# A change to a kernel

A Trainium2 kernel in Tile. Each change is traced through the code before it is run; then its result is given, and at the end why.

## The inputs

From the reference program:

~~~python
D_MODEL = 1024
BATCH = 1
SEQ = 256
DEPTH = 2
CHUNK = 64
EPS = 1e-6
LRU_WIDTH = D_MODEL
LRU_BLOCKS = 16
LRU_BLOCK_DIM = LRU_WIDTH // LRU_BLOCKS
LRU_CONV = 4
LRU_C = 8.0
RET_QK_DIM = 256
RET_V_DIM = 512
RET_HEADS = D_MODEL // RET_QK_DIM
RET_QK = RET_HEADS * RET_QK_DIM
RET_V = RET_HEADS * RET_V_DIM
ROPE_BASE = 10000.0
SC_WIDTH = D_MODEL
SC_CONV = 3
D_FF = 2816
SPLIT_SIZES = (LRU_WIDTH, LRU_WIDTH, RET_QK, RET_QK, RET_V, RET_V,
               SC_WIDTH, SC_WIDTH, SC_WIDTH, 3 * D_MODEL)
MIX_IN = sum(SPLIT_SIZES)
DEPTH_2 = 1
HEAD_DIM = 64
N_HEADS_A = 8
N_KV_A = 2
GROUP_A = N_HEADS_A // N_KV_A
WINDOW_A = 128
N_HEADS_B = 8
DILATED_PATTERNS = ((128, 1), (512, 4), (2048, 16))
WIDTH_A = N_HEADS_A * HEAD_DIM
WIDTH_B = N_HEADS_B * HEAD_DIM
D_MIX = WIDTH_A + WIDTH_B
KV_WIDTH_A = N_KV_A * HEAD_DIM
D_IN_PROJ = WIDTH_A + 2 * KV_WIDTH_A + 3 * WIDTH_B
N_BIAS_HEADS = N_HEADS_A + N_HEADS_B
NUM_BUCKETS = 32
MAX_DISTANCE = 1024
D_FF_2 = 4 * D_MODEL
def setup_inputs(seed=0):
    out = dict(first_inputs(seed))
    for name, value in second_inputs(seed + 1).items():
        if name != "x":
            out[name + "_2"] = value
    return out
def setup_inputs(seed=0):
    import zlib
    import numpy as np
    out = dict(_drawn_inputs(seed))
    spreads = {}
    factors = {'lru_b_a': 8.0,
     'lru_b_x': 8.0,
     'ffn2_pre_g': 3.499,
     'ffn2_post_g': 4.916,
     'g_pre_mix_2': 3.913,
     'sink_a_2': 8.0,
     'g_out_a_2': 33.301,
     'g_out_b_2': 34.359,
     'g_post_mix_2': 17.157,
     'g_pre_mlp_2': 20.73,
     'g_post_mlp_2': 26.655,
     'b_ple_gate_2': 38.738,
     'g_post_ple_2': 36.418}
    for name, (base, spread) in spreads.items():
        noise = np.random.default_rng([zlib.crc32(name.encode()), seed]).standard_normal(out[name].shape)
        drawn = base * np.exp(spread * noise) if base else spread * noise
        out[name] = __import__('jax').numpy.asarray(drawn.astype(out[name].dtype))
    for name, factor in factors.items():
        out[name] = (out[name] * factor).astype(out[name].dtype)
    return out
~~~

## The kernel

This version passes the check below.

~~~python
import math
from contextlib import ExitStack
import numpy as np
import concourse.bass as bass
import concourse.tile as tile
from concourse import mybir
from concourse._compat import with_exitstack
from concourse.masks import make_identity
F32 = mybir.dt.float32
F32R = mybir.dt.float32r
I32 = mybir.dt.int32
AF = mybir.ActivationFunctionType
ALU = mybir.AluOpType
AX = mybir.AxisListType
P = 128
D = 1024
S = 256
L = 2
DFF = 2816
EPS = 1e-6
NG = 334
NEG = -1e30
CONV = 2
WR = 6
WG = 8
WL0 = 6
WL1 = 7
WS0 = 8
WS1 = 12
NRAW = 3
NW = 5
NGN = 3
NB4 = 12
NB2 = 6
WH = 6
WU = 9
WM = 12
WT = 6
GAINS = (
    ["ffn1_pre_g", "ffn1_post_g", "mix_pre_g", "mix_post_g", "ffn2_pre_g", "ffn2_post_g"],
    ["g_pre_mix_2", "g_post_mix_2", "g_pre_mlp_2", "g_post_mlp_2", "g_post_ple_2", "b_ple_gate_2"],
)
GROW = {}
for _l in range(L):
    for _n in GAINS[0]:
        GROW[_n, _l] = len(GROW)
for _n in GAINS[1]:
    GROW[_n, 0] = len(GROW)
GROW["g_out_2", 0] = len(GROW)
@with_exitstack
def build(ctx: ExitStack, tc: tile.TileContext, a: dict, plan: list, stop=None):
    nc = tc.nc
    V, A, G, T = nc.vector, nc.scalar, nc.gpsimd, nc.tensor
    def pool(name, bufs, **kw):
        return ctx.enter_context(tc.tile_pool(name=name, bufs=bufs, **kw))
    const = pool("const", 1)
    rawp = pool("raw", NRAW)
    wp = pool("w", NW)
    gp = pool("g", NGN)
    b4p = pool("b4", NB4)
    b2p = pool("b2", NB2)
    sm = pool("sm", 6)
    psO = pool("pso", 2, space=bass.MemoryType.PSUM)
    psC = pool("psc", 2, space=bass.MemoryType.PSUM)
    psT = pool("pst", 2, space=bass.MemoryType.PSUM)
    dram = pool("dram", 1, space=bass.MemoryType.DRAM)
    ident = const.tile([P, P], F32, name="ident")
    make_identity(nc, ident)
    mhalf = const.tile([P, 1], F32, name="mhalf")
    G.memset(mhalf, -0.5)
    junk = const.tile([P, D], mybir.dt.bfloat16, name="junk")
    x = [const.tile([P, D], F32, name=f"x{t}") for t in range(2)]
    uh = [const.tile([P, 8, P], F32R, name=f"uh{t}") for t in range(2)]
    ul = [const.tile([P, 8, P], F32R, name=f"ul{t}") for t in range(2)]
    r2 = [None, None]
    count = [0]
    pend = []
    tail = [None]
    def b4(name, dt=F32):
        return b4p.tile([P, D], dt, tag="b4", name=name)
    def b2(name, dt=F32):
        return b2p.tile([P, 512], dt, tag="b2", name=name)
    def small(name, n=1):
        return sm.tile([P, n], F32, tag=f"sm{n}", name=name)
    def tpbank(name="tp"):
        return psT.tile([P, 512], F32, tag="tp", name=name)
    def convert(wh, wl, raw, sl):
        A.copy(wh[:, sl], raw[:, sl])
        V.tensor_tensor(wl[:, sl], raw[:, sl], wh[:, sl].bitcast(F32), ALU.subtract)
    def load(rec, parts):
        gi = len(plan)
        plan.append(rec)
        raw = rawp.tile([P, 2048], F32, tag="raw", name=f"raw{gi}")
        wh = wp.tile([P, 2048], F32R, tag="wh", name=f"wh{gi}")
        wl = wp.tile([P, 2048], F32R, tag="wl", name=f"wl{gi}")
        step = 2048 // parts
        for h in range(0, 2048, step):
            tail[0] = nc.sync.dma_start(raw[:, h:h + step], a["wts"][gi, :, h:h + step])
        return raw, wh, wl
    def fetch(dst, src):
        with tc.issue_after(tail[0].ins if hasattr(tail[0], "ins") else tail[0]):
            nc.sync.dma_start(dst, src)
    ready = {}
    def grp(*rec):
        n = rec[-1]
        if rec in ready:
            raw, wh, wl = ready.pop(rec)
        else:
            raw, wh, wl = load(rec, 1)
            step = 2048 // CONV
            for h in range(0, 2048, step):
                convert(wh, wl, raw, slice(h, h + step))
        return wh.rearrange("p (k n) -> p k n", n=n), wl.rearrange("p (k n) -> p k n", n=n)
    def mm3(ps, xh, xl, wh, wl, first, last):
        T.matmul(ps, xh, wh, start=first, stop=False)
        T.matmul(ps, xh, wl, start=False, stop=False)
        T.matmul(ps, xl, wh, start=False, stop=last)
        count[0] += 1
        while pend and pend[0][0] <= count[0]:
            pend.pop(0)[1]()
    def later(n, fn):
        due = count[0] + n
        i = len(pend)
        while i and pend[i - 1][0] > due:
            i -= 1
        pend.insert(i, (due, fn))
    def flush():
        while pend:
            pend.pop(0)[1]()
    def gain(name, l=0):
        g = gp.tile([P, D], F32, tag="gain", name=f"gain_{name}_{l}")
        fetch(g, a["gains"][GROW[name, l]].partition_broadcast(P))
        return g
    def rstd(src, mul, n):
        ss = small("ss")
        A.activation(junk[:, :n], src, AF.Square, accum_out=ss)
        return inv_rms(ss, mul, n)
    def inv_rms(ss, mul, n):
        ms = small("ms")
        G.tensor_scalar(ms, ss, mul / n, mul * EPS, ALU.mult, ALU.add)
        r = small("r")
        G.tensor_tensor(r, ms, mhalf, ALU.pow)
        return r
    def split(hi, lo, src):
        A.copy(hi, src)
        V.tensor_tensor(lo, src, hi.bitcast(F32), ALU.subtract)
    def transp(src, n, cb, wait=0):
        def bank(b):
            m = min(4, n - b)
            tp = tpbank().rearrange("p (j n) -> p j n", n=P)
            for j in range(m):
                T.transpose(tp[:, j, :], src[:, (b + j) * P:(b + j + 1) * P], ident)
            cb(b, m, tp[:, :m, :])
        for b in range(0, n, 4):
            if wait:
                later(wait + b // 4, lambda b=b: bank(b))
            else:
                bank(b)
    def tr_split(hi, lo, src, n, wait=0):
        transp(src, n, lambda b, m, tp: split(hi[:, b:b + m, :], lo[:, b:b + m, :], tp), wait)
    def pre_boundary(gpost, gpre):
        xg = []
        for t in range(2):
            g = b4(f"xg{t}")
            V.tensor_tensor(g, x[t], gpre, ALU.mult)
            xg.append(g)
        V.tensor_tensor(gpre, gpre, gpost, ALU.mult)
        return xg, gpre
    def boundary(t, o, gpost, mul, pre, wait=0):
        if pre is not None:
            xg, gg = pre
            u = b4(f"u{t}")
            V.tensor_tensor(u, o, gg, ALU.mult)
        t1 = b4(f"t1_{t}")
        V.tensor_tensor(t1, o, gpost, ALU.mult)
        r = rstd(o, mul, D)
        if pre is not None:
            V.scalar_tensor_tensor(u, u, r, xg[t], ALU.mult, ALU.add)
            tr_split(uh[t], ul[t], u, 8, wait)
        V.scalar_tensor_tensor(x[t], t1, r, x[t], ALU.mult, ALU.add)
        if pre is not None:
            r2[t] = rstd(x[t], 1.0, D)
    def win(name, l, c0, n=512):
        kn = 2048 // n
        return [grp(name, l, k, kn, c0, n) for k in range(0, 8, kn)]
    def wout(name, l, k0, nk):
        return [grp(name, l, k, 2, 0, D) for k in range(k0, k0 + nk, 2)]
    def proj(gs, t, n=512, n0=0, nn=None):
        nn = n if nn is None else nn
        ps = psC.tile([P, 512], F32, tag="c", name="c")[:, :nn]
        kn = 2048 // n
        for k in range(8):
            wh, wl = gs[k // kn]
            sl = slice(n0, n0 + nn)
            mm3(ps, uh[t][:, k, :], ul[t][:, k, :], wh[:, k % kn, sl], wl[:, k % kn, sl], k == 0, k == 7)
        return ps
    def new_o():
        return [psO.tile([P, D], F32, tag="o", name=f"o{t}") for t in range(2)]
    def acc_out(o, gs, xh, xl, first, last):
        for gi, (wh, wl) in enumerate(gs):
            for j in range(2):
                k = 2 * gi + j
                for n in range(2):
                    sl = slice(n * 512, n * 512 + 512)
                    mm3(o[:, sl], xh[:, k, :], xl[:, k, :], wh[:, j, sl], wl[:, j, sl],
                        first and k == 0, last and k == 2 * len(gs) - 1)
    def hl(name):
        hh = b4(name + "h", F32R).rearrange("p (t k n) -> p t k n", t=2, n=P)
        ll = b4(name + "l", F32R).rearrange("p (t k n) -> p t k n", t=2, n=P)
        return hh, ll
    def ffn(l, w, gpost, gpre):
        o = new_o()
        hs = {}
        widths = [512] * 5 + [256]
        def gate(c, t, gs, sil):
            n = widths[c]
            ps = proj(gs, t, n)
            sil[t] = b2("sil")[:, :n]
            A.activation(sil[t], ps, AF.Silu, scale=r2[t])
        def up(c, t, gs, sil):
            n = widths[c]
            ps = proj(gs, t, n)
            V.scalar_tensor_tensor(sil[t], ps, r2[t], sil[t], ALU.mult, ALU.mult)
            tr_split(hs[c][0][:, t], hs[c][1][:, t], sil[t], n // P, WH)
        def out(c, gs, t):
            acc_out(o[t], gs, hs[c][0][:, t], hs[c][1][:, t], c == 0, c == 5)
        def wo(c):
            return wout(w + "_w_out", l, c * 4, widths[c] // P)
        for c in range(6):
            n = widths[c]
            hs[c] = hl(f"h{c}")
            sil = [None, None]
            g_gs = win(w + "_w_in", l, c * 512, n)
            if c == 0:
                gate(c, 0, g_gs, sil)
                u_gs = win(w + "_w_in", l, DFF + c * 512, n)
                up(c, 0, u_gs, sil)
                gate(c, 1, g_gs, sil)
                up(c, 1, u_gs, sil)
            else:
                for t in range(2):
                    gate(c, t, g_gs, sil)
                u_gs = win(w + "_w_in", l, DFF + c * 512, n)
                for t in range(2):
                    up(c, t, u_gs, sil)
            if c >= 2:
                gs = wo(c - 2)
                for t in range(2):
                    out(c - 2, gs, t)
        g4, g5 = wo(4), wo(5)
        gpo = gain(*gpost)
        pre = pre_boundary(gpo, gain(*gpre))
        for t in range(2):
            out(4, g4, t)
            out(5, g5, t)
            boundary(t, o[t], gpo, 4.0, pre, WU)
    cst = const.tile([P, L, 12, 8], F32, name="cst")
    CW, CB, BA, BX, LAM, SW = 0, 4, 5, 6, 7, 8
    cos = const.tile([P, 2, P], F32, name="cos")
    sin = const.tile([P, 2, P], F32, name="sin")
    nsp = const.tile([P, L, 8], F32, name="nsp")
    psp = const.tile([P, L, 8], F32, name="psp")
    def prep():
        fetch(cst, a["cst"])
        posi = const.tile([P, 2], I32, name="posi")
        fetch(posi, a["positions"])
        posf = const.tile([P, 2], F32, name="posf")
        V.tensor_copy(posf, posi)
        ang = b2("ang")[:, :256].rearrange("p (t f) -> p t f", f=P)
        invf = b2("invf")[:, :P]
        fetch(invf, a["invf"].partition_broadcast(P))
        for t in range(2):
            V.tensor_scalar(ang[:, t, :], invf, posf[:, t:t + 1], None, ALU.mult)
        kk = b2("kk").rearrange("p (a t f) -> p a t f", a=2, f=P)
        kh, kl = kk[:, 0], kk[:, 1]
        magic = 12582912.0
        V.tensor_scalar(kl, ang, 1.0 / (2 * math.pi), magic, ALU.mult, ALU.add)
        V.tensor_scalar(kl, kl, magic, None, ALU.subtract)
        V.tensor_scalar(kh, kl, 1.0 / 2048.0, magic, ALU.mult, ALU.add)
        V.tensor_scalar(kh, kh, magic, 2048.0, ALU.subtract, ALU.mult)
        V.tensor_tensor(kl, kl, kh, ALU.subtract)
        rest = 2 * math.pi
        for i in range(4):
            e = math.floor(math.log2(rest))
            q = 2.0 ** (e - 11)
            c = math.floor(rest / q) * q
            rest -= c
            for k in (kh, kl):
                V.scalar_tensor_tensor(ang, k, -c, ang, ALU.mult, ALU.add)
        lim = 3.1415925
        V.tensor_scalar(ang, ang, lim, -lim, ALU.min, ALU.max)
        A.activation(sin, ang, AF.Sin)
        A.activation(ang, ang, AF.Abs)
        hpi = const.tile([P, 1], F32, name="hpi")
        G.memset(hpi, math.pi / 2)
        A.activation(cos, ang, AF.Sin, bias=hpi, scale=-1.0)
        lam = cst[:, :, LAM, :]
        e = const.tile([P, L, 8], F32, name="lse")
        z = const.tile([P, L, 8], F32, name="lsz")
        z2 = const.tile([P, L, 8], F32, name="lsz2")
        A.activation(e, lam, AF.Abs)
        A.activation(e, e, AF.Exp, scale=-1.0)
        V.tensor_scalar(z, e, 2.0, None, ALU.add)
        V.reciprocal(z, z)
        V.tensor_tensor(z, z, e, ALU.mult)
        V.tensor_tensor(z2, z, z, ALU.mult)
        V.memset(e, 1.0 / 17.0)
        for n in (15, 13, 11, 9, 7, 5, 3, 1):
            V.tensor_tensor(e, e, z2, ALU.mult)
            V.tensor_scalar(e, e, 1.0 / n, None, ALU.add)
        V.tensor_tensor(e, e, z, ALU.mult)
        V.tensor_scalar(z, lam, -1.0, 0.0, ALU.mult, ALU.max)
        V.scalar_tensor_tensor(e, e, 2.0, z, ALU.mult, ALU.add)
        V.tensor_scalar(psp, e, 8.0, None, ALU.mult)
        V.tensor_scalar(nsp, e, -8.0, None, ALU.mult)
    def mixer(l, gpost, gpre):
        W = "w_mix_in"
        def chunk_tok(c0, n, cb):
            gs = [win(W, l, c0 + 512 * c) for c in range(n)]
            for t in range(2):
                for c in range(n):
                    cb(c, t, proj(gs[c], t))
        def chunks(c0, n, cb):
            for c in range(n):
                gs = win(W, l, c0 + 512 * c)
                for t in range(2):
                    cb(c, t, proj(gs, t))
        def ch(tile_):
            return tile_.rearrange("p (k s) -> p k s", s=S)
        def to_ch(dst, tmp, t):
            def cb(b, m, tp):
                A.copy(dst[:, b:b + m, t * P:(t + 1) * P], tp)
            transp(tmp, 4, cb, WT)
        xa = [None, None]
        def xa_cb(c, t, ps):
            if xa[c] is None:
                xa[c] = ch(b4(f"xa{c}"))
            tmp = b2("xat")
            A.activation(tmp, ps, AF.Copy, scale=r2[t])
            to_ch(xa[c], tmp, t)
        wab = gp.tile([P, 2, 8, 64], F32, tag="gain", name="wab")
        fetch(wab, a["wab"][l])
        chunk_tok(0, 2, xa_cb)
        def col(row, k):
            return cst[:, l, row, k:k + 1]
        lru = []
        ya = [None, None]
        def lru_half(c):
            xt = xa[c]
            xc = ch(b4(f"xc{c}"))
            for j in range(4):
                k = 4 * c + j
                A.activation(xc[:, j, :], xt[:, j, :], AF.Identity, bias=col(CB, k), scale=col(CW + 3, k))
                for s in range(1, 4):
                    V.scalar_tensor_tensor(xc[:, j, s:], xt[:, j, :S - s], col(CW + 3 - s, k), xc[:, j, s:],
                                           ALU.mult, ALU.add)
            rr, ii = ch(b4(f"rr{c}")), ch(b4(f"ii{c}"))
            for g, (dst, brow) in enumerate(((rr, BA), (ii, BX))):
                for j0 in range(0, 4, 2):
                    ps = tpbank().rearrange("p (j s) -> p j s", s=S)
                    for j in range(2):
                        for b in (0, 64):
                            T.matmul(ps[b:b + 64, j, :], wab[b:b + 64, g, 4 * c + j0 + j, :], xc[b:b + 64, j0 + j, :],
                                     start=True, stop=True)
                    for j in range(2):
                        A.activation(dst[:, j0 + j, :], ps[:, j, :], AF.Sigmoid, bias=col(brow, 4 * c + j0 + j))
            V.tensor_tensor(ii, ii, xc, ALU.mult)
            aa, tt = ch(b4(f"aa{c}")), ch(b4(f"tt{c}"))
            for j in range(4):
                k = 4 * c + j
                A.activation(aa[:, j, :], rr[:, j, :], AF.Exp, scale=nsp[:, l, k:k + 1])
                A.activation(tt[:, j, :], rr[:, j, :], AF.Tanh, scale=psp[:, l, k:k + 1])
            V.tensor_tensor(rr, aa, aa, ALU.mult)
            V.scalar_tensor_tensor(tt, rr, 1.0, tt, ALU.add, ALU.mult)
            A.activation(tt, tt, AF.Sqrt)
            V.tensor_tensor(tt, tt, ii, ALU.mult)
            V.memset(aa[:, :, 0:1], 0.0)
            V.tensor_tensor_scan(rr.rearrange("p k s -> p (k s)"), aa.rearrange("p k s -> p (k s)"),
                                 tt.rearrange("p k s -> p (k s)"), 0.0, ALU.mult, ALU.add)
            V.tensor_tensor(rr, rr, ya[c], ALU.mult)
            h, lo = ch(b4(f"lh{c}", F32R)), ch(b4(f"ll{c}", F32R))
            split(h, lo, rr)
            lru.append((h, lo))
        def ya_cb(c, t, ps):
            if ya[c] is None:
                ya[c] = ch(b4(f"ya{c}"))
            tmp = b2("yat")
            A.activation(tmp, ps, AF.Gelu_apprx_tanh, scale=r2[t])
            to_ch(ya[c], tmp, t)
        chunks(1024, 2, ya_cb)
        later(WL0, lambda: lru_half(0))
        later(WL1, lambda: lru_half(1))
        pt = [None, None]
        for c in range(2):
            scs = [None, None]
            gs = win(W, l, 9216 + 512 * c)
            for t in range(2):
                scs[t] = b2("scs")
                A.activation(scs[t], proj(gs, t), AF.Copy, scale=r2[t])
            pt[c] = ch(b4(f"pt{c}"))
            gs = win(W, l, 10240 + 512 * c)
            for t in range(2):
                V.scalar_tensor_tensor(scs[t], proj(gs, t), r2[t], scs[t], ALU.mult, ALU.mult)
                to_ch(pt[c], scs[t], t)
        sco = []
        for c in range(2):
            z = ch(b4(f"z{c}"))
            for j in range(4):
                k = 4 * c + j
                A.activation(z[:, j, :], pt[c][:, j, :], AF.Copy, scale=col(SW + 2, k))
                for s in range(1, 3):
                    V.scalar_tensor_tensor(z[:, j, s:], pt[c][:, j, :S - s], col(SW + 2 - s, k), z[:, j, s:],
                                           ALU.mult, ALU.add)
            gs = win(W, l, 8192 + 512 * c)
            h, lo = ch(b4(f"sh{c}", F32R)), ch(b4(f"sl{c}", F32R))
            for t in range(2):
                tmp = b2("sbt")
                A.activation(tmp, proj(gs, t), AF.Copy, scale=r2[t])
                def cb(b, m, tp, z=z, h=h, lo=lo, sl=slice(t * P, (t + 1) * P)):
                    V.tensor_tensor(z[:, :, sl], tp, z[:, :, sl], ALU.mult)
                    split(h[:, :, sl], lo[:, :, sl], z[:, :, sl])
                transp(tmp, 4, cb, WT)
            sco.append((h, lo))
        acc = [None, None]
        def branch(name, parts):
            o = new_o()
            for c in range(2):
                gs = wout(name, l, 4 * c, 4)
                for t in range(2):
                    sl = slice(t * P, (t + 1) * P)
                    acc_out(o[t], gs, parts[c][0][:, :, sl], parts[c][1][:, :, sl], c == 0, c == 1)
            return o
        def gate_first(o):
            def cb(c, t, ps):
                if acc[t] is None:
                    acc[t] = b4(f"acc{t}")
                sg = b2("sg")
                A.activation(sg, ps, AF.Sigmoid, scale=r2[t])
                sl = slice(512 * c, 512 * c + 512)
                V.tensor_tensor(acc[t][:, sl], o[t][:, sl], sg, ALU.mult)
            return cb
        def gate_add(o):
            def cb(c, t, ps):
                sg = b2("sg")
                A.activation(sg, ps, AF.Sigmoid, scale=r2[t])
                sl = slice(512 * c, 512 * c + 512)
                V.tensor_tensor(sg, o[t][:, sl], sg, ALU.mult)
                V.tensor_tensor(acc[t][:, sl], acc[t][:, sl], sg, ALU.add)
            return cb
        o = branch("w_lru_out", lru)
        chunks(11264, 2, gate_first(o))
        o = branch("w_sc_out", sco)
        chunks(13312, 2, gate_add(o))
        qT, kT = [None, None], [None, None]
        def rope_cb(dst):
            def cb(c, t, ps):
                if dst[c] is None:
                    dst[c] = ch(b4("qkh", F32R)), ch(b4("qkl", F32R))
                pv = ps.rearrange("p (e f) -> p e f", f=P)
                av, bv = b2("ra"), b2("rb")
                cb_ = cos[:, t:t + 1, :].to_broadcast([P, 4, P])
                sb_ = sin[:, t:t + 1, :].to_broadcast([P, 4, P])
                V.scalar_tensor_tensor(av.rearrange("p (e f) -> p e f", f=P), pv, r2[t], cb_, ALU.mult, ALU.mult)
                V.scalar_tensor_tensor(bv.rearrange("p (e f) -> p e f", f=P), pv, r2[t], sb_, ALU.mult, ALU.mult)
                a4 = av.rearrange("p (h e f) -> p h e f", e=2, f=P)
                b4_ = bv.rearrange("p (h e f) -> p h e f", e=2, f=P)
                V.tensor_tensor(a4[:, :, 0, :], a4[:, :, 0, :], b4_[:, :, 1, :], ALU.subtract)
                V.tensor_tensor(a4[:, :, 1, :], a4[:, :, 1, :], b4_[:, :, 0, :], ALU.add)
                sl = slice(t * P, (t + 1) * P)
                transp(av, 4, lambda b, m, tp: split(dst[c][0][:, :, sl], dst[c][1][:, :, sl], tp), WT)
            return cb
        dec = []
        for h2 in range(2):
            d = gp.tile([P, 2, 384], F32, tag="gain", name=f"dec{h2}")
            fetch(d, a["dec"][:, 2 * h2:2 * h2 + 2, :])
            dec.append(d)
        chunks(2048, 2, rope_cb(qT))
        chunks(3072, 2, rope_cb(kT))
        sc = []
        def scores(h2):
            st = b4(f"s{h2}")[:, :768].rearrange("p (h n) -> p h n", n=384)
            for hh in range(2):
                ps = tpbank("sp")
                for jt, (c0, i0) in enumerate(((0, 0), (256, P))):
                    for e in range(2):
                        for p_, (i, j) in enumerate(((0, 0), (0, 1), (1, 0))):
                            T.matmul(ps[:, c0:c0 + S - i0], kT[h2][i][:, 2 * hh + e, jt * P:(jt + 1) * P],
                                     qT[h2][j][:, 2 * hh + e, i0:], start=e + p_ == 0, stop=e == 1 and p_ == 2)
                V.tensor_tensor(st[:, hh, :], ps[:, :384], dec[h2][:, hh, :], ALU.mult)
            sc.append(st)
        later(WS0, lambda: scores(0))
        later(WS1, lambda: scores(1))
        vv = {}
        def v_cb(c, t, ps):
            if c % 2 == 0:
                vv[t, c // 2] = [b4("v", F32R).rearrange("p (h n) -> p h n", n=512) for _ in range(2)]
            vh, vl = [v[:, c % 2, :] for v in vv[t, c // 2]]
            A.activation(vh, ps, AF.Copy, scale=r2[t])
            V.scalar_tensor_tensor(vl, ps, r2[t], vh.bitcast(F32), ALU.mult, ALU.subtract)
        def v_pair(h2):
            chunks(4096 + 1024 * h2, 2, lambda c, t, ps: v_cb(c + 2 * h2, t, ps))
        rets = []
        def ret_head(h):
            rh, rl = hl(f"ret{h}")
            gs = win(W, l, 6144 + 512 * h)
            st = [b2("st", F32R)[:, :384] for _ in range(2)]
            split(st[0], st[1], sc[h // 2][:, h % 2, :])
            for t in range(2):
                sg = b2("sg")
                A.activation(sg, proj(gs, t), AF.Silu, scale=r2[t])
                ps = tpbank("av")
                prods = [(st[i][:, (j + t) * P:(j + t + 1) * P], vv[j, h // 2][k][:, h % 2, :])
                         for j in range(t + 1) for i, k in ((0, 0), (0, 1), (1, 0))]
                for n, (lhs, rhs) in enumerate(prods):
                    T.matmul(ps, lhs, rhs, start=n == 0, stop=n == len(prods) - 1)
                r = rstd(ps, 1.0, 512)
                V.scalar_tensor_tensor(sg, ps, r, sg, ALU.mult, ALU.mult)
                tr_split(rh[:, t], rl[:, t], sg, 4, WR)
            rets.append((rh, rl))
        o = new_o()
        def ret_out(h):
            gs = wout("w_ret_out", l, 4 * h, 4)
            for t in range(2):
                acc_out(o[t], gs, rets[h][0][:, t], rets[h][1][:, t], h == 0, h == 3)
        v_pair(0)
        ret_head(0)
        ret_head(1)
        ret_out(0)
        v_pair(1)
        ret_head(2)
        ret_out(1)
        ret_head(3)
        ret_out(2)
        ret_out(3)
        mix = [None, None]
        cbg = gate_add(o)
        def gb_cb(c, t, ps):
            if mix[t] is None:
                mix[t] = (b4(f"mh{t}", F32R).rearrange("p (k n) -> p k n", n=P),
                          b4(f"ml{t}", F32R).rearrange("p (k n) -> p k n", n=P))
            cbg(c, t, ps)
            tr_split(mix[t][0][:, 4 * c:4 * c + 4, :], mix[t][1][:, 4 * c:4 * c + 4, :],
                     acc[t][:, 512 * c:512 * c + 512], 4, WG)
        chunk_tok(12288, 2, gb_cb)
        gs = wout("w_mix_out", l, 0, 8)
        gpo = gain(*gpost)
        pre = pre_boundary(gpo, gain(*gpre))
        o = new_o()
        for t in range(2):
            acc_out(o[t], gs, mix[t][0], mix[t][1], True, True)
            boundary(t, o[t], gpo, 1.0, pre, WM)
    class Done(Exception):
        pass
    def mark(name):
        if stop == name:
            raise Done
    def bias_prep():
        tab = const.tile([33, 16], F32, name="tab")
        fetch(tab[:32, :], a["rel_bias_table_2"])
        V.memset(tab[32:33, :], 1.0)
        row = dram.tile([16, 512], F32, name="row")
        for i in range(2):
            oh = b2("oh")[:33, :]
            fetch(oh, a["onehot"][i])
            ps = tpbank("bps")[:8, :]
            T.matmul(ps, tab[:, 8 * i:8 * i + 8], oh, start=True, stop=True)
            rs = b2("rs")[:8, :]
            V.tensor_copy(rs, ps)
            fetch(row[8 * i:8 * i + 8, :], rs)
        return row
    def block2(row):
        W = "w_in_2"
        row_t, row_o = row.tensor, row.offset
        def tb(h0):
            t_ = gp.tile([P, 2, 384], F32, tag="gain", name="tb")
            fetch(t_, bass.AP(row_t, row_o + h0 * 512 + 1, [[1, P], [2048, 2], [1, 384]]))
            return t_
        sink = const.tile([P, 8], F32, name="sink")
        fetch(sink, a["sink_a_2"][0].partition_broadcast(P))
        def chT(name):
            return b4(name).rearrange("p (k s) -> p k s", s=S)
        def qk_cb(dst, t, ps):
            tmp = b2("qkt")
            A.activation(tmp, ps, AF.Copy, scale=r2[t])
            transp(tmp, 4, lambda b, m, tp: A.copy(dst[:, :, t * P:(t + 1) * P], tp), WT)
        kva = b4("kva").rearrange("p (a t n) -> p a t n", a=4, t=2)
        ka = kva[:, 0].rearrange("p t n -> p (t n)")
        va = kva[:, 1]
        def kva_cb(t, ps):
            tmp = b2("kvt")
            A.activation(tmp[:, :P], ps[:, :P], AF.Copy, scale=r2[t])
            A.activation(va[:, t, :], ps[:, P:2 * P], AF.Copy, scale=r2[t])
            transp(tmp, 1, lambda b, m, tp: A.copy(ka[:, t * P:(t + 1) * P], tp[:, 0, :]), WT)
        sk = sink.rearrange("p (e i) -> p i e", e=2)
        class Attn:
            def __init__(self, is_b):
                self.is_b = is_b
                self.den = sm.tile([P, 4, 2, 2], F32, tag="den", name="den", bufs=2)
                self.mx = sm.tile([P, 4, 2, 2], F32, tag="mx", name="mx", bufs=2)
                self.raw = b4("pvs")
                self.s = {}
            def probs(self, i, q, kk):
                tbl = tb((8 if self.is_b else 0) + i)
                ps = psO.tile([P, D], F32, tag="o", name="sp").rearrange("p (e t j) -> p e t j", e=2, t=2)
                for t in range(2):
                    for e in range(2):
                        T.matmul(ps[:, e, t, :], q[64 * e:64 * e + 64, i, t * P:(t + 1) * P],
                                 kk[64 * e:64 * e + 64, :], start=True, stop=True)
                s = self.s[i] = b4("s").rearrange("p (e t j) -> p e t j", e=2, t=2)
                for e in range(2):
                    tv = bass.AP(tbl.tensor, tbl.offset + 384 * e + 255, [tbl.ap[0], [P, 2], [-1, S]])
                    V.scalar_tensor_tensor(s[:, e], ps[:, e], 0.125, tv, ALU.mult, ALU.add)
                m = self.mx[:, i]
                V.tensor_reduce(m, s, axis=AX.X, op=ALU.max)
                if not self.is_b:
                    V.tensor_tensor(m, m, sk[:, i, :].unsqueeze(2).to_broadcast([P, 2, 2]), ALU.max)
                nm = small("nm", 4).rearrange("p (e t) -> p e t", e=2)
                V.tensor_scalar(nm, m, -1.0, None, ALU.mult)
                for t in range(2):
                    for e in range(2):
                        A.activation(s[:, e, t, :], s[:, e, t, :], AF.Exp, bias=nm[:, e, t:t + 1],
                                     accum_out=self.den[:, i, e, t:t + 1])
            def values(self, i, vt):
                s = self.s.pop(i)
                pts = []
                for t in range(2):
                    tp = tpbank().rearrange("p (e j n) -> p e j n", e=2, j=2)
                    for e in range(2):
                        for j in range(2):
                            T.transpose(tp[:, e, j, :], s[:, e, t, j * P:(j + 1) * P], ident)
                    pt = b2("pt").rearrange("p (e j n) -> p e j n", e=2, j=2)
                    if t == 0:
                        V.tensor_copy(pt, tp)
                    else:
                        A.copy(pt, tp)
                    pts.append(pt)
                pv = tpbank("pv")[:, :256].rearrange("p (t e d) -> p t e d", t=2, e=2)
                for t in range(2):
                    for e in range(2):
                        for j in range(2):
                            T.matmul(pv[:, t, e, :], pts[t][:, e, j, :], vt(j, 4 * e + i), start=j == 0, stop=j == 1)
                A.copy(self.raw.rearrange("p (t e i d) -> p t e i d", t=2, e=2, i=4)[:, :, :, i, :], pv)
            def finish(self):
                den = self.den
                if not self.is_b:
                    es = small("es", 16).rearrange("p (i e t) -> p i e t", e=2, t=2)
                    V.tensor_tensor(es, sk.unsqueeze(3).to_broadcast([P, 4, 2, 2]), self.mx, ALU.subtract)
                    A.activation(es, es, AF.Exp)
                    V.tensor_tensor(den, den, es, ALU.add)
                V.reciprocal(den, den)
                hi, lo = hl("ao")
                raw = self.raw.rearrange("p (t n) -> p t n", t=2)
                for t in range(2):
                    out = raw[:, t]
                    ov = out.rearrange("p (e i d) -> p e i d", e=2, d=64)
                    rd = den[:, :, :, t].rearrange("p i e -> p e i").unsqueeze(3).to_broadcast([P, 2, 4, 64])
                    V.tensor_tensor(ov, ov, rd, ALU.mult)
                    r = rstd(out, 1.0, 512)
                    g0 = 512 if self.is_b else 0
                    V.scalar_tensor_tensor(out, out, r, goa[:, g0:g0 + 512], ALU.mult, ALU.mult)
                    tr_split(hi[:, t], lo[:, t], out, 4)
                return hi, lo
        qa, qb, kb = chT("qa"), chT("qb"), chT("kb")
        vb = b4("vb").rearrange("p (t n) -> p t n", t=2)
        gq = win(W, 0, 0)
        gk = win(W, 0, 512, 256)
        for t in range(2):
            qk_cb(qa, t, proj(gq, t))
            kva_cb(t, proj(gk, t, 256))
        flush()
        goa = gain("g_out_2")
        at_a = Attn(False)
        va_of = lambda j, h: va[:, j, 64 * (h // 4):64 * (h // 4) + 64]
        vb_of = lambda j, h: vb[:, j, 64 * h:64 * h + 64]
        at_a.probs(0, qa, ka)
        at_a.probs(1, qa, ka)
        at_a.values(0, va_of)
        at_a.probs(2, qa, ka)
        at_a.values(1, va_of)
        at_a.probs(3, qa, ka)
        at_a.values(2, va_of)
        at_a.values(3, va_of)
        oa_ = at_a.finish()
        gq = win(W, 0, 768)
        for t in range(2):
            qk_cb(qb, t, proj(gq, t))
        gk = win(W, 0, 1280)
        for t in range(2):
            qk_cb(kb, t, proj(gk, t))
        flush()
        at_b = Attn(True)
        at_b.probs(0, qb, kb[:, 0, :])
        at_b.probs(1, qb, kb[:, 1, :])
        gv = win(W, 0, 1792)
        for t in range(2):
            A.activation(vb[:, t, :], proj(gv, t), AF.Copy, scale=r2[t])
        at_b.values(0, vb_of)
        at_b.probs(2, qb, kb[:, 2, :])
        at_b.values(1, vb_of)
        at_b.probs(3, qb, kb[:, 3, :])
        at_b.values(2, vb_of)
        at_b.values(3, vb_of)
        ob_ = at_b.finish()
        praw = b4("praw")[:, :512].rearrange("p (k s) -> p k s", s=S)
        fetch(praw, a["pT"])
        ph, pl = b2("ph", F32R).rearrange("p (k s) -> p k s", s=S), b2("pl", F32R).rearrange("p (k s) -> p k s", s=S)
        split(ph, pl, praw)
        o = new_o()
        gsa = wout("w_o_2", 0, 0, 4)
        acc_out(o[0], gsa, oa_[0][:, 0], oa_[1][:, 0], True, False)
        ple = [b4(f"ple{t}") for t in range(2)]
        wh, wl = grp("w_ple_proj_2", 0, 0, 2, 0, D)
        for t in range(2):
            for c in range(2):
                ps = psC.tile([P, 512], F32, tag="c", name="c")
                sl, st = slice(512 * c, 512 * c + 512), slice(t * P, (t + 1) * P)
                for k in range(2):
                    mm3(ps, ph[:, k, st], pl[:, k, st], wh[:, k, sl], wl[:, k, sl], k == 0, k == 1)
                A.copy(ple[t][:, sl], ps)
        gsb = wout("w_o_2", 0, 4, 4)
        gpo = gain("g_post_mix_2")
        pre = pre_boundary(gpo, gain("g_pre_mlp_2"))
        for t in range(2):
            if t == 1:
                acc_out(o[1], gsa, oa_[0][:, 1], oa_[1][:, 1], True, False)
            acc_out(o[t], gsb, ob_[0][:, t], ob_[1][:, t], False, True)
            boundary(t, o[t], gpo, 1.0, pre, WM)
        mark("attn")
        o = new_o()
        hs = {}
        def up(c, t, gs):
            ps = proj(gs, t)
            h = b2("mh")
            A.activation(h, ps, AF.Relu, scale=r2[t])
            V.tensor_tensor(h, h, h, ALU.mult)
            tr_split(hs[c][0][:, t], hs[c][1][:, t], h, 4, WH)
        def down(c, gs, t):
            acc_out(o[t], gs, hs[c][0][:, t], hs[c][1][:, t], c == 0, c == 7)
        for c in range(8):
            if c != 1:
                hs[c] = hl(f"h{c}")
            if c == 0:
                g0 = win("w_up_2", 0, 0)
                hs[1] = hl("h1")
                g1 = win("w_up_2", 0, 512)
                for t in range(2):
                    up(0, t, g0)
                    up(1, t, g1)
            elif c > 1:
                gs = win("w_up_2", 0, 512 * c)
                for t in range(2):
                    up(c, t, gs)
                gs = wout("w_down_2", 0, 4 * (c - 2), 4)
                for t in range(2):
                    down(c - 2, gs, t)
        g6, g7 = wout("w_down_2", 0, 24, 4), wout("w_down_2", 0, 28, 4)
        gpo = gain("g_post_mlp_2")
        for t in range(2):
            down(6, g6, t)
            down(7, g7, t)
            boundary(t, o[t], gpo, 1.0, None)
            tr_split(uh[t], ul[t], x[t], 8, WU)
        gs = [win("w_ple_gate_2", 0, 512 * c) for c in range(2)]
        bg = gain("b_ple_gate_2")
        gpo = gain("g_post_ple_2")
        for t in range(2):
            z, pg = b4(f"z{t}"), b4(f"pg{t}")
            V.tensor_tensor(pg, ple[t], gpo, ALU.mult)
            parts = [(0, 0, 512), (1, 0, 512)] if t == 0 else [(0, 0, 512), (1, 0, 256), (1, 256, 256)]
            ss = small("ssp", len(parts))
            for i, (c, n0, n) in enumerate(parts):
                sl = slice(512 * c + n0, 512 * c + n0 + n)
                V.tensor_tensor(z[:, sl], proj(gs[c], t, 512, n0, n), bg[:, sl], ALU.add)
                A.activation(z[:, sl], z[:, sl], AF.Sigmoid)
                V.tensor_tensor(ple[t][:, sl], z[:, sl], ple[t][:, sl], ALU.mult)
                A.activation(junk[:, :n], ple[t][:, sl], AF.Square, accum_out=ss[:, i:i + 1])
                V.tensor_tensor(pg[:, sl], z[:, sl], pg[:, sl], ALU.mult)
            tot = small("tot")
            V.tensor_reduce(tot, ss, axis=AX.X, op=ALU.add)
            r = inv_rms(tot, 1.0, D)
            for h in range(0, D, 512):
                sl = slice(h, h + 512)
                V.scalar_tensor_tensor(x[t][:, sl], pg[:, sl], r, x[t][:, sl], ALU.mult, ALU.add)
                nc.sync.dma_start(a["out"][t * P:(t + 1) * P, sl], x[t][:, sl])
    try:
        g0 = const.tile([P, 8], F32, name="g0")
        def first_u(t, between):
            for b in range(0, 8, 4):
                tp = tpbank().rearrange("p (j n) -> p j n", n=P)
                for j in range(4):
                    k = b + j
                    T.transpose(tp[:, j, :], x[t][:, k * P:(k + 1) * P], ident)
                for j in range(4):
                    k = b + j
                    A.activation(uh[t][:, k, :], tp[:, j, :], AF.Copy, scale=g0[:, k:k + 1])
                    V.scalar_tensor_tensor(ul[t][:, k, :], tp[:, j, :], g0[:, k:k + 1], uh[t][:, k, :].bitcast(F32),
                                           ALU.mult, ALU.subtract)
                    between(k)
        with tc.manual_schedule(engines={mybir.EngineType.Activation, mybir.EngineType.DVE}):
            A.copy(junk[:, :P], ident)
            nc.sync.dma_start(x[0], a["x"][:P, :])
            nc.sync.dma_start(g0, a["g0"])
            recs = [("ffn1_w_in", 0, k, 4, c, 512) for c in (0, DFF) for k in (0, 4)]
            for i in range(2):
                ready[recs[i]] = load(recs[i], 4 - 2 * i)
            nc.sync.dma_start(x[1], a["x"][P:, :])
            for i in range(2, 4):
                ready[recs[i]] = load(recs[i], 1)
            raw, wh, wl = ready[recs[0]]
            def between(k):
                if k in (0, 2, 4, 6):
                    convert(wh, wl, raw, slice(256 * k, 256 * k + 512))
            first_u(0, between)
            r2[0] = rstd(x[0], 1.0, D)
            for i in range(1, 4):
                raw, wh, wl = ready[recs[i]]
                for h in range(0, 2048, 1024):
                    convert(wh, wl, raw, slice(h, h + 1024))
                if i == 2:
                    first_u(1, lambda k: None)
                    r2[1] = rstd(x[1], 1.0, D)
        for l in range(L):
            ffn(l, "ffn1", ("ffn1_post_g", l), ("mix_pre_g", l))
            mark(f"x{l}a")
            if l == 0:
                prep()
                row = bias_prep()
            mixer(l, ("mix_post_g", l), ("ffn2_pre_g", l))
            mark(f"x{l}b")
            ffn(l, "ffn2", ("ffn2_post_g", l), ("ffn1_pre_g", 1) if l == 0 else ("g_pre_mix_2", 0))
            mark(f"x{l}c")
        block2(row)
    except Done:
        for t in range(2):
            nc.sync.dma_start(a["out"][t * P:(t + 1) * P, :], x[t])
def _bucket(rel):
    half, exact = 16, 8
    n = np.abs(rel)
    nf = np.maximum(n, 1).astype(np.float32)
    large = exact + (np.log(nf / np.float32(exact)) / np.float32(math.log(1024 / exact))
                     * np.float32(half - exact)).astype(np.int32)
    return np.where(rel > 0, half, 0) + np.where(n < exact, n, np.minimum(large, half - 1))
def _constants():
    c = {}
    c["invf"] = np.power(10000.0, (-np.arange(P, dtype=np.float32) / np.float32(P)).astype(np.float64)).astype(np.float32)
    i = np.arange(S)
    ci, cj = i[None, :] // 64, i[:, None] // 64
    dist = np.abs(i[None, :] - i[:, None]).astype(np.float64)
    dec = np.zeros((P, 4, 384), np.float32)
    for h in range(4):
        m = np.where(cj <= ci, np.exp(np.log1p(-2.0 ** (-5.0 - h)) * dist), 0.0) / 16.0
        dec[:, h, :S] = m[:P]
        dec[:, h, S:] = m[P:, P:]
    c["dec"] = dec
    rel = np.arange(512) - 255
    cnt = (np.abs(rel) <= 64) * 1 + (rel % 4 == 0) * 1 + (rel % 16 == 0) * 1
    oh = np.zeros((2, 33, 512), np.float32)
    b = _bucket(rel)
    for k, ok in enumerate((np.abs(rel) <= 128, cnt > 0)):
        oh[k, b[ok], np.nonzero(ok)[0]] = 1.0
        oh[k, 32, ~ok] = NEG
    oh[1, 32, cnt > 0] = np.log(cnt[cnt > 0].astype(np.float64)).astype(np.float32)
    c["onehot"] = oh[:, :, ::-1]
    return c
def _layout(inputs):
    d = {}
    d["x"] = inputs["x"][0]
    d["positions"] = inputs["positions"].astype(np.int32).reshape(2, P).T
    rows = np.zeros((len(GROW), D), np.float32)
    for (n, l), r in GROW.items():
        if n == "g_out_2":
            rows[r] = np.concatenate([inputs["g_out_a_2"][0], inputs["g_out_b_2"][0]])
        else:
            rows[r] = inputs[n][l]
    d["gains"] = rows
    d["g0"] = inputs["ffn1_pre_g"][0].reshape(8, P).T
    def cols(v):
        return v.reshape(L, -1, 8, P).transpose(3, 0, 1, 2)
    d["cst"] = np.concatenate([cols(inputs[n]) for n in (
        "lru_conv_w", "lru_conv_b", "lru_b_a", "lru_b_x", "lru_lambda", "sc_conv_w")]
        + [np.zeros((P, L, 1, 8), np.float32)], axis=2)
    w = np.stack([inputs["lru_w_a"], inputs["lru_w_x"]], axis=1).reshape(L, 2, 8, P, 64)
    d["wab"] = w.transpose(0, 3, 1, 2, 4)
    d["rel_bias_table_2"] = inputs["rel_bias_table_2"]
    d["sink_a_2"] = inputs["sink_a_2"]
    d["pT"] = inputs["p_2"][0, 0].T.reshape(2, P, S).transpose(1, 0, 2)
    d.update(_constants())
    return {k: np.ascontiguousarray(v) for k, v in d.items()}
def _weights(inputs, plan):
    w2 = inputs["w_in_2"]
    perm = np.arange(w2.shape[2])
    halves = np.arange(512).reshape(2, 4, 64).transpose(1, 0, 2).reshape(-1)
    for c in (0, 768, 1280):
        perm[c:c + 512] = c + halves
    src = dict(inputs)
    src["w_in_2"] = w2[:, :, perm]
    w = np.empty((NG, P, 2048), np.float32)
    for i, (name, l, k0, kn, c0, n) in enumerate(plan):
        blk = src[name][l][k0 * P:(k0 + kn) * P, c0:c0 + n]
        w[i] = blk.reshape(kn, P, n).transpose(1, 0, 2).reshape(P, 2048)
    return w
def _program(inputs, stop=None):
    import concourse.bacc as _bacc
    nc = _bacc.Bacc("TRN2", target_bir_lowering=False, num_devices=1)
    arrays = _layout(inputs)
    args = {n: nc.dram_tensor(n, v.shape, mybir.dt.from_np(v.dtype), kind="ExternalInput").ap()
            for n, v in arrays.items()}
    args["wts"] = nc.dram_tensor("wts", (NG, P, 2048), F32, kind="ExternalInput").ap()
    args["out"] = nc.dram_tensor("out", (S, D), F32, kind="ExternalOutput").ap()
    plan = []
    with tile.TileContext(nc) as tc:
        build(tc, args, plan, stop)
    arrays["wts"] = _weights(inputs, plan)
    return nc, arrays, plan
def kernel(**inputs):
    from concourse.bass_utils import run_bass_kernel_spmd as _run
    inputs = {k: np.asarray(v) for k, v in inputs.items()}
    nc, arrays, _ = _program(inputs)
    r = _run(nc, [arrays], core_ids=[0])
    return r.results[0]["out"].reshape(1, S, D)
~~~

## The check

Each version is built for the chip and then run in the instruction-level simulator with its race detector on. The run must end, and the outputs must be finite and agree with the reference within bounds. A version can fail by a data race, a semaphore race, a deadlock, NaN or inf, wrong values, a read of memory that it has not written, or a refusal by the build. The simulator fills memory that was never written with NaN and refuses most reads of bytes that still belong to an earlier tile. Tile gives a tile its slot at its first write; tiles of one tag take their slots in the order in which the code first writes them, while other ready work may be reordered; a deadlock over slots is found when the kernel is built.

## Change 1, to the kernel above

~~~diff
--- before.py
+++ after.py
@@ -21,10 +21,12 @@
 NG = 334
 NEG = -1e30
 CONV = 2
+WSTEP = 2
+WY = 3
 WR = 6
 WG = 8
-WL0 = 6
-WL1 = 7
+WL0 = 8
+WL1 = 10
 WS0 = 8
 WS1 = 12
 NRAW = 3
@@ -32,7 +34,7 @@
 NGN = 3
 NB4 = 12
 NB2 = 6
-WH = 6
+WH = 12
 WU = 9
 WM = 12
 WT = 6
@@ -156,6 +158,18 @@
                 later(wait + b // 4, lambda b=b: bank(b))
             else:
                 bank(b)
+    def flip(dst, src, n, wait, done=None):
+        sv = src[:, :n * P].rearrange("p (k n) -> p k n", n=P)
+        def strip(q):
+            for j in range(4):
+                V.transpose(dst[32 * j:32 * j + 32, :, 32 * q:32 * q + 32], sv[32 * q:32 * q + 32, :, 32 * j:32 * j + 32])
+            if q == 3 and done:
+                done()
+        for q in range(4):
+            later(wait + q * WSTEP, lambda q=q: strip(q))
+    def dve_split(hi, lo, src, n, wait):
+        t_ = b2("ht")[:, :n * P].rearrange("p (k n) -> p k n", n=P)
+        flip(t_, src, n, wait, lambda: split(hi, lo, t_))
     def tr_split(hi, lo, src, n, wait=0):
         transp(src, n, lambda b, m, tp: split(hi[:, b:b + m, :], lo[:, b:b + m, :], tp), wait)
     def pre_boundary(gpost, gpre):
@@ -221,7 +235,7 @@
             n = widths[c]
             ps = proj(gs, t, n)
             V.scalar_tensor_tensor(sil[t], ps, r2[t], sil[t], ALU.mult, ALU.mult)
-            tr_split(hs[c][0][:, t], hs[c][1][:, t], sil[t], n // P, WH)
+            dve_split(hs[c][0][:, t, :n // P], hs[c][1][:, t, :n // P], sil[t], n // P, WH)
         def out(c, gs, t):
             acc_out(o[t], gs, hs[c][0][:, t], hs[c][1][:, t], c == 0, c == 5)
         def wo(c):
@@ -386,7 +400,7 @@
                 ya[c] = ch(b4(f"ya{c}"))
             tmp = b2("yat")
             A.activation(tmp, ps, AF.Gelu_apprx_tanh, scale=r2[t])
-            to_ch(ya[c], tmp, t)
+            flip(ya[c][:, :, t * P:(t + 1) * P], tmp, 4, WY)
         chunks(1024, 2, ya_cb)
         later(WL0, lambda: lru_half(0))
         later(WL1, lambda: lru_half(1))
@@ -515,7 +529,7 @@
                     T.matmul(ps, lhs, rhs, start=n == 0, stop=n == len(prods) - 1)
                 r = rstd(ps, 1.0, 512)
                 V.scalar_tensor_tensor(sg, ps, r, sg, ALU.mult, ALU.mult)
-                tr_split(rh[:, t], rl[:, t], sg, 4, WR)
+                dve_split(rh[:, t], rl[:, t], sg, 4, WR)
             rets.append((rh, rl))
         o = new_o()
         def ret_out(h):
@@ -733,7 +747,7 @@
             h = b2("mh")
             A.activation(h, ps, AF.Relu, scale=r2[t])
             V.tensor_tensor(h, h, h, ALU.mult)
-            tr_split(hs[c][0][:, t], hs[c][1][:, t], h, 4, WH)
+            dve_split(hs[c][0][:, t], hs[c][1][:, t], h, 4, WH)
         def down(c, gs, t):
             acc_out(o[t], gs, hs[c][0][:, t], hs[c][1][:, t], c == 0, c == 7)
         for c in range(8):
~~~

### Trace

1. The diff by hunk.
   - Constants: `WSTEP = 2` and `WY = 3` are new; `WL0` goes 6→8, `WL1` 7→10, `WH` 6→12.
   - `flip` issues 16 `V.transpose` block moves in four deferred strips, SBUF to SBUF. `dve_split` takes a new `b2` tile `"ht"` and splits it after strip 3.
   - `ffn.up`: PE transposes through `psT` become `dve_split` into `hs[c]`.
   - `ya_cb`: `to_ch` becomes `flip` into half of `ya[c]`.
   - `ret_head`: `tr_split` becomes `dve_split` at `WR` = 6.
   - `block2.up`: the same, at `WH`.

2. Are the indices right? VectorE transposes 32×32 blocks only, as the Trainium skill's VectorE page says. Strip q, block j reads `sv[32q:32q+32, :, 32j:32j+32]` and writes `dst[32j:32j+32, :, 32q:32q+32]`, both [32, n, 32]. Within each k, dst[32j+a, k, 32q+b] = src[32q+b, 128k+32j+a]. For q=0, j=3, element a=1, b=2, source row 2, column 128k+97 goes to partition 97, column 2. That is the full 128×128 transpose. The 16 (q, j) pairs cover every byte of `dst`, for n=4 and n=2.

3. Are the operands legal? Source and destination are F32 in SBUF (`sil`, `yat`, `sg`, `mh` to `ht` or `ya`), no PSUM. Start partitions are 0/32/64/96 with 32 rows. Input and output quadrants differ for j≠q; the page's hang rule needs two SBUF tensor inputs, and a transpose has one. Start quadrants that change from one transpose to the next only cause holding. The 3-D pattern runs in whole 32-element runs, so each block is one k. The skill does not say that such a pattern is refused.

4. Does the split see a complete `ht`? `strip` calls `done()` after its own four transposes at q=3, and strips have due counts wait, +2, +4, +6. `later` inserts after entries of equal due, so order holds. All 16 writes precede `split` in program order, and Tile tracks the dependencies. The lambda holds its own `t_`, and `lambda q=q` binds the strip.

5. Ya timing. Each `proj` is 8 counts. Put the end of c=1, t=1 at 0; the ya calls fall at −24, −16, −8, 0. Strips for c=0,t=1 end at −16+9 = −7; c=1,t=0 ends at 1; c=1,t=1 runs at 3, 5, 7, 9. `later(WL0...)` fires at 8 and reads `ya[0]`, complete. `lru_half(1)` fires at 10 and reads `ya[1]`, whose last strip is at 9. The old value 7 would have read too early; the new one does not.

6. Do the moved `lru_half` calls overfill `b4` (12 slots)? At 8: xa0, xa1, ya0, ya1 plus xc, rr, ii, aa, tt, h, lo = 11. At 10: xa1, ya1, h0, lo0 plus 7 = 11. `pt[0]` is first written by `to_ch` at 24+6 = 30, after both. No cycle appears here.

7. Is `hs[c]` complete before `out(c)`?
   - First trip, c=0: order gate0, up0 (ends 16), gate1, up1 (ends 32). Strips at 28..34 and 44..50. `out(0)` runs in c=2, after c=1 (32–64) and c=2's projections (64–96), so at 96.
   - Middle trip, started at 0: up0 ends 24, up1 32; splits at 42 and 50; its `out` comes two chunks later.
   - Last trip, c=5, n=256: splits at 42 and 50; `out(3)` takes 32–48, `out(4, ·, 0)` 48–56, then `out(5, ·, 0)` starts at 56. It reads a finished `hs[5]`; its [:, t, :2] slice matches the two k blocks that `wo(5)` needs. `out(5, ·, 1)` is later still.

8. `b2` slots (6) in `ffn`. `ht` takes its slot at strip 0, not at the `tile()` call. Early peak: at count 48, sil1, ht1 (44–50) and c=1's two sil tiles, four. At 80: c=1's sil1 and ht1 (76–82) plus c=2's two, four. For c≥2, chunks are 48 long, so fewer overlap. Nothing remains pending when `prep` takes `b2` tiles, since c=5's strips end at 50 and the outs continue beyond it.

9. `ret_head`, counted from head 0. t=0 ends at 8 → strips 14..20; t=1 at 16 → 22..28. Head 1: 24 → 30..36, 32 → 38..44. `ret_out(0)` starts at 32 and needs 28. `v_pair(1)` occupies 48–80. Head 2 ends at 96, splits by 108; `ret_out(1)` 96–112 needs 44. Head 3 ends at 128, strips 134, 136, 138, 140; `ret_out(2)` 128–144 needs 108; `ret_out(3)` starts at 144 and needs 140. The margin is four counts, and it holds.

10. Could `ret_head` lock `b2`? First-write order: st, st, sg00(8), ht00(14), sg01(16), st', st'(16), ht01(22), sg10(24), ht10(30), sg11(32). At 24 live: sg01, ht01, st', st', sg10 = 5. Even if slots turned strictly in order, sg10 would take sg00's (free at 20), ht10 would take ht00's (20), sg11 would take sg01's (28). `b4` peak: around 100–112, acc ×2, second vv ×4, rets[1] ×2, rets[2] ×2 = 10. Later first writes of `rets` only shorten lifetimes.

11. `block2.up`. c=0 calls end at 8, 16, 24, 32; strips 20–26, 28–34, 36–42, 44–50. At 24 live: mh00, mh10, ht00, mh01 = 4; at 48: mh11, ht11, mh20, mh21 = 4. `down(0)` starts at 48 and needs 42. Last trip, c=7: ups end at 8 and 16, splits at 26 and 34; `down(5)` 16–32, `down(6, ·, 0)` 32–40, `down(7, ·, 0)` from 40. Complete.

12. What goes with the removed PE transposes? Their `psT` banks and PSUM evacuations only; other `tpbank` users keep their order. Same-engine transpose then subtract on VectorE needs a semaphore, since the VectorE page warns that DRAIN does not order a read after a write; these are ordinary Tile accesses with overlapping bytes, none inside `tile_critical`, so Tile supplies it.

13. Weighing. No fault was met. The riskiest new access is `lru_half(1)` reading `ya[1]` one count after its last strip, closed by `WL1 = 10` against 3+6 = 9; next is `ret_out(3)` at 144 against 140. The remaining doubt is the builder's handling of the 3-D fp32 `V.transpose`, which no printed line speaks against. The forecast is a pass.

Verdict before the run: it passes the check (chance of passing: 83 in 100).

### Result

The version passed the check.

## Why change 1 passed

A near version read memory that it had not written, or went out of bounds:

~~~text
RuntimeError: Attempt to read data for sbuf tensor ya1_2052 (id: 230) accessed memory that's potentially conflicting with
  - xg0_1518 (line 88, id: 164)
~~~

From that version to this one (the hunks that bear on the fault; 6 others are left out):

~~~diff
--- before.py
+++ after.py
@@ -22,16 +22,10 @@
 NEG = -1e30
 CONV = 2
-F_XA = 0
 WSTEP = 2
 WY = 3
-F_YA = 1
-F_P = 0
-F_SB = 0
-F_R = 1
-F_QK = 0
 WR = 6
 WG = 8
-WL0 = 6
-WL1 = 7
+WL0 = 8
+WL1 = 10
 WS0 = 8
 WS1 = 12
@@ -409,5 +401,5 @@
             tmp = b2("yat")
             A.activation(tmp, ps, AF.Gelu_apprx_tanh, scale=r2[t])
-            to_ch(ya[c], tmp, t, F_YA)
+            flip(ya[c][:, :, t * P:(t + 1) * P], tmp, 4, WY)
         chunks(1024, 2, ya_cb)
         later(WL0, lambda: lru_half(0))
~~~

The tightest place is `lru_half`, which reads `ya[c]` in `V.tensor_tensor(rr, rr, ya[c], ALU.mult)`. After the change each half of `ya[c]` is filled by four deferred strips, queued at `later(wait + q * WSTEP, ...)`. With `WY = 3` and `WSTEP = 2`, the last `ya_cb` call's strips fall due 3, 5, 7 and 9 counts later.

Tile orders accesses in the order the code writes them, so a read traced before its write gets no dependency on that write. The `lru_half` calls must therefore be queued so that each runs after the last strip of the `ya[c]` it reads. `WL0 = 8` follows `ya[0]`, whose last `ya_cb` call comes 16 counts before the final one, so its last strip falls at −7. `WL1 = 10` follows `ya[1]`, complete at 9.

The near version ran the same flip for `ya` (`F_YA = 1`, same `WY`) but kept `WL0 = 6` and `WL1 = 7`. Its `lru_half(1)` came before the strip at 9. The strip due at 7 was queued earlier than that call and so ran first; only strip 3, columns 224 to 255, was unwritten. The simulator stopped at a read of `ya1`, whose bytes still belonged to `xg0`. The other printed lines remove flags, and the hunks left out are said not to bear on the fault, so the two wait constants are the effective difference.

The trace in hindsight. The forecast was right. Step 5 decided it: it set 9 against `WL1` and said the old 7 "would have read too early", which the near version's message bears out.
Step 10's first-write order is right, but its `b4` peak omits `sc[1]`, which `ret_head(3)` still reads at 112; the count is 11 of 12 slots, which still fits.
Step 8's "Nothing remains pending" is too broad: `boundary` has queued the t=1 transposes of `u` at `WU`, but these hold `b4` and `psT` slots, not `b2`, so its conclusion stands.
Step 12's "none inside `tile_critical`" agrees with the printed code.
The pass settles step 13's doubt about the 3-D fp32 `V.transpose` for build and simulator; no chip run is shown.

To carry over. When a producer is moved into deferred pieces, compare the due count of its last piece with the due count of every deferred reader, since Tile orders accesses only as the code issues them.
